# A change to a kernel

A Trainium2 kernel in Tile. Each change is traced through the code before it is run; then its result is given, and at the end why.

## The inputs

From the reference program:

~~~python
D_MODEL = 1024
BATCH = 1
SEQ = 1024
DEPTH = 1
MLA_HEADS = 8
QK_NOPE = 64
QK_ROPE = 32
V_HEAD = 64
Q_LORA = 256
KV_LORA = 128
ROPE_THETA = 10000.0
Q_BLOCK = 128
MLA_WIDTH = MLA_HEADS * V_HEAD
RWKV_HEADS = 8
RWKV_HEAD = 64
RWKV_WIDTH = RWKV_HEADS * RWKV_HEAD
DECAY_LORA = 64
A_LORA = 64
GATE_LORA = 128
GN_EPS = 64e-5
N_BRANCHES = 2
MIX_WIDTH = MLA_WIDTH + RWKV_WIDTH
FFN_HIDDEN = 2816
CONV_WIDTH = 3
NORM_EPS = 1e-6
MLA_COLS = Q_LORA + KV_LORA + QK_ROPE
RWKV_COLS = 3 * RWKV_WIDTH + A_LORA + 2 * DECAY_LORA + 2 * GATE_LORA
GATE_COLS = N_BRANCHES * D_MODEL
IN_COLS = MLA_COLS + RWKV_COLS + GATE_COLS
GLA_HEADS = 4
GLA_DK = 64
GLA_DV = 128
GLA_QK_WIDTH = GLA_HEADS * GLA_DK
GLA_WIDTH = GLA_HEADS * GLA_DV
GATE_RANK = 16
GATE_NORMALIZER = 16.0
CHUNK = 64
CONV_WIDTH_2 = D_MODEL // 2
CONV_GROUPS = 8
CONV_K = 3
MIX_WIDTH_2 = GLA_WIDTH + CONV_WIDTH_2
D_FF = int(math.ceil(8 * D_MODEL / 3 / 256) * 256)
COL_Q = GLA_QK_WIDTH
COL_K = GLA_QK_WIDTH
def setup_inputs(seed=0):
    out = dict(first_inputs(seed))
    for name, value in second_inputs(seed + 1).items():
        if name != "x":
            out[name + "_2"] = value
    return out
def setup_inputs(seed=0):
    import zlib
    import numpy as np
    out = dict(_drawn_inputs(seed))
    spreads = {}
    factors = {'q_a_norm_g': 8.0,
     'kv_a_norm_g': 8.0,
     'qn_norm_g': 8.0,
     'qr_norm_g': 8.0,
     'kn_norm_g': 8.0,
     'kr_norm_g': 8.0,
     'w2': 57.617,
     'ln_x_b': 14.53,
     'ffn_conv_b': 4.086,
     'b_gate_2': 8.0,
     'gla_norm_g_2': 24.45,
     'norm2_g_2': 5.06,
     'norm_f_g_2': 8.028,
     'a0': 6.959,
     'k_k': 5.621,
     'k_a': 5.123,
     'ln_x_g': 5.934,
     'norm_ffn_g': 2.739}
    for name, (base, spread) in spreads.items():
        noise = np.random.default_rng([zlib.crc32(name.encode()), seed]).standard_normal(out[name].shape)
        drawn = base * np.exp(spread * noise) if base else spread * noise
        out[name] = __import__('jax').numpy.asarray(drawn.astype(out[name].dtype))
    for name, factor in factors.items():
        out[name] = (out[name] * factor).astype(out[name].dtype)
    return out
~~~

## The kernel

This version passes the check below. Parts that the changes do not touch are left out, as marked.

~~~python
import math
from contextlib import ExitStack
import numpy as np
import concourse.bass as bass
import concourse.tile as tile
from concourse import mybir
from concourse.masks import make_identity
F32 = mybir.dt.float32
F32R = mybir.dt.float32r
I32 = mybir.dt.int32
AF = mybir.ActivationFunctionType
ALU = mybir.AluOpType
AX = mybir.AxisListType
P = 128
T = 1024
D = 1024
KD = D // P
NCH = 16
# ... lines 19 to 23 left out
QSCALE = 1.0 / math.sqrt(96.0)
HALF = (slice(0, 512), slice(512, 1024))
def _wt(w):
    k, c = w.shape
    return np.ascontiguousarray(w.reshape(k // P, P, c // P, P).transpose(2, 1, 0, 3).reshape(c // P, P, k))
# ... lines 29 to 34 stand in the diff
ORDER = (1, 2, 6, 5, 3, 7, 4)
GROUPS = [(0, 4), (4, 4), (8, 3)]
def _wd(w):
    t = w.reshape(NF // 2, 2, P, KD, P).transpose(3, 2, 1, 0, 4)
    return np.concatenate([np.ascontiguousarray(t[:, :, :, p0:p0 + n]).reshape(-1) for p0, n in GROUPS])
ROT = np.concatenate([np.arange(16, 32), np.arange(0, 16)])
def layout(inp):
    a = {k: np.asarray(v) for k, v in inp.items()}
    o = {}
    o["xT"] = np.ascontiguousarray(a["x"][0].T.reshape(KD, P, T))
    o["pos"] = np.ascontiguousarray(a["positions"].reshape(1, T))
    w = a["w_in"][0]
    rw = w[:, 416:2400]
    lo = rw[:, 1536:]
    order = [lo[:, 0:128], lo[:, 128:192], lo[:, 128:192], lo[:, 192:320], lo[:, 320:448]]
    for j in range(4):
        for b in range(3):
            order.append(rw[:, b * 512 + j * P: b * 512 + (j + 1) * P])
# ... lines 53 to 58 left out
    def mu(v):
        lo = v[1536:]
        parts = [lo[0:128], lo[128:192], lo[128:192], lo[192:320], lo[320:448]]
# ... lines 62 to 107 left out
    one = np.ones(32)
# ... lines 109 to 115 left out
class Prog:
    def __init__(self, nc, tc, I, O, stop=None):
        self.nc, self.tc, self.I, self.O, self.stop = nc, tc, I, O, stop
# ... lines 119 to 130 left out
    def act(self, tables, *a, **k):
        self.acts(tables)
        ins = self.nc.scalar.activation(*a, **k).ins
        self.after(ins, self.pre)
        self.tab.append(ins)
    def t(self, pool, shape, tag, dt=F32, **kw):
        return pool.tile(shape, dt, tag=tag, name=self.nm(tag), **kw)
    def v(self, name, i=0):
        o = self.voff[name] + i
        return self.vec[:, o:o + 1]
    def split(self, hi, lo, src, lo_eng=None):
        nc = self.nc
        nc.scalar.copy(hi, src)
        (lo_eng or nc.gpsimd).tensor_tensor(out=lo, in0=src, in1=hi, op=ALU.subtract)
    def wload(self, ap, n, lo_eng=None):
        raw = self.t(self.wraw, [P, 1024], "wraw")
        hi = self.t(self.wsp, [P, 1024], "whi", F32R)
        lo = self.t(self.wsp, [P, 1024], "wlo", F32R)
# ... lines 149 to 151 left out
    def mm3(self, ps, w, x, k, nk, m=P, halves=(0, 1), wcol=None):
        nc = self.nc
        whi, wlo = w
        xhi, xlo = x
# ... lines 156 to 160 left out
    def dense(self, ap, xs, w=None):
        w = w or self.wload(ap, len(xs) * P)
        ps = self.t(self.psA, [P, T], "mm")
# ... lines 164 to 166 left out
    def rstd(self, out, ss, scale, tmp, eps=None):
        nc = self.nc
        self.act(LNEXP, tmp, ss, AF.Ln, bias=(self.eps if eps is None else eps)[:ss.shape[0], :], scale=scale)
        self.act(LNEXP, out, tmp, AF.Exp, scale=-0.5)
    def consts(self, pool):
# ... lines 172 to 178 left out
        self.ident = self.t(pool, [P, P], "ident")
        make_identity(nc, self.ident)
        self.ones = self.t(pool, [P, P], "ones")
# ... lines 182 to 186 left out
        self.eps = self.t(pool, [P, 1], "eps")
# ... lines 188 to 202 left out
        V = lambda n, c: self.vec[:, self.voff[n]:self.voff[n] + c]
# ... lines 204 to 206 left out
        self.half = {}
# ... lines 208 to 218 left out
    def prologue(self):
        nc = self.nc
        self.rb = self.t(self.hp, [P, T], "rb")
        xs = []
        for k in range(KD):
# ... lines 224 to 233 left out
            sq = self.t(self.xp, [P, T], "xsq", bufs=3)
# ... lines 235 to 247 left out
        self.act(LNEXP, self.rb, tmp, AF.Exp, scale=-0.5)
# ... lines 249 to 254 left out
        nc.scalar.activation(o, u, AF.Copy, scale=self.c0[:, i:i + 1])
# ... lines 256 to 265 left out
        ps = self.dense(self.I["w_in"][i], xs, self.w0 if i == 0 else None)
# ... lines 267 to 282 left out
        nc, I, W = self.nc, self.I, self.wlo
        js = slice(j * P, (j + 1) * P)
# ... lines 285 to 297 left out
        ps = self.t(self.psA, [P, T], "mm")
        self.mmf(ps, W[0:64, 0, js], self.la[0:64])
        at = self.scr()[:, :T]
        self.act(TANH, at, ps, AF.Tanh, bias=self.half["a0"][:, j:j + 1], scale=0.5)
        sq = self.scr()[:, :T]
        nc.scalar.activation(sq, k, AF.Square, scale=self.v("k_k", j))
        ps = self.t(self.psA, [P, T], "mm")
# ... lines 305 to 308 left out
        self.act(LNEXP, rn, rn, AF.Exp, scale=-0.5)
# ... lines 310 to 319 left out
        ps = self.t(self.psA, [P, T], "mm")
# ... lines 321 to 323 left out
        nc.scalar.activation(bo, bo, AF.Identity, bias=self.v("ln_b", j))
        nc.sync.dma_start(out=self.d_bon[j], in_=bo)
        ps = self.t(self.psA, [P, T], "mm")
# ... lines 327 to 429 left out
        ps = [self.t(psum, [P, 512], f"mmf{h}") for h in range(2)]
# ... lines 431 to 444 left out
        for _ in range(n):
# ... lines 446 to 451 left out
        c3 = float(np.float32(2 * math.pi - c1 - c2))
        big = 12582912.0
        lo, hi = min(cos[0], sin[0]), max(cos[1], sin[1])
# ... lines 455 to 468 left out
        nc, I = self.nc, self.I
# ... lines 470 to 477 left out
        tq, tk = tl("tq"), tl("tk")
# ... lines 479 to 493 left out
        def ssq(u, lhsT, n, sq=None):
# ... lines 495 to 508 left out
        rb = s_()
# ... lines 510 to 513 left out
        rb = s_()
# ... lines 515 to 518 left out
        rb = s_()
# ... lines 520 to 583 left out
    def attention(self, pool, p2):
# ... lines 585 to 595 left out
        def scores(h, i):
            if i == 0:
# ... lines 598 to 601 left out
                Q = [self.t(p2, [P, T], f"q{n}", F32R) for n in range(2)]
# ... lines 603 to 608 left out
            Q, K, _ = heads[h]
            c = slice(i * P, (i + 1) * P)
            st = self.t(p2, [P, 6], "st", bufs=4)
# ... lines 612 to 625 left out
        def weighted(h, i, st, pr):
# ... lines 627 to 633 left out
            for hk in range(2):
# ... lines 635 to 638 left out
                dst = [x[:, hk * 4:hk * 4 + 4, (i % 2) * P:(i % 2 + 1) * P] for x in pt]
# ... lines 640 to 654 left out
        todo = [(h, i) for h in range(8) for i in range(8)]
# ... lines 656 to 662 left out
    def rwkv_scan(self, jj, pool, p2):
        nc = self.nc
        js = slice(2 * jj, 2 * jj + 2)
        st, ot = [], [None, None]
# ... lines 667 to 674 left out
        def block(d, q):
# ... lines 676 to 685 left out
            gs = []
            for h in range(2):
                hs = slice(h * 64, h * 64 + 64)
# ... lines 689 to 708 left out
            kv = self.t(p2, [64, 2, 2, P], f"kv{d}")
# ... lines 710 to 716 left out
        for step in range(NCH):
            for d in range(2):
                c = step if d == 0 else NCH - 1 - step
                cc = c % 2
                if step % 2 == 0:
                    blk[d], ot[d] = nxt[d], self.t(p2, [P, 2, P], f"ot{d}")
                ar, y, uv, gs, tm, kv = blk[d]
                s0, s1 = st[d][step % 2], st[d][(step + 1) % 2]
                sw = scaled(d, step % 2, c)
                U = self.t(self.psC, [P, 512], f"c{d}")
                for p in range(2):
                    nc.tensor.matmul(U[:, p * P:(p + 1) * P], ar[:, p, cc, :], s0[:, p, :], start=True, stop=True)
                ra = self.t(p2, [P, 2, P], f"ra{d}")
# ... lines 730 to 739 left out
                for h in range(2):
                    hs = slice(h * 64, h * 64 + 64)
# ... lines 742 to 749 left out
                if step % 2 == 1:
                    o4 = ot[d].rearrange("p j (h v) -> p (j h) v", v=64)
                    s, sq = self.t(p2, [P, 3, 4], f"gn{d}"), self.t(p2, [P, 4, 64], f"gq{d}")
                    by = lambda i: s[:, i, :].unsqueeze(2).broadcast_to([P, 4, 64])
# ... lines 754 to 764 left out
    def rwkv_out(self, j, each):
# ... lines 766 to 769 left out
        for d in range(2):
            ot = self.big("got").rearrange("p (i c) -> p i c", c=P)
# ... lines 772 to 774 left out
            yield
            yy = self.big("fin")
            b = []
            for h, c in enumerate(HALF):
                b = b or self.gbank()
                ps = b.pop(0)
                for i in range(4):
                    nc.tensor.transpose(ps[:, i * P:(i + 1) * P], ot[:, 4 * h + i, :], self.ident)
                nc.vector.scalar_tensor_tensor(out=yy[:, c], in0=ps, scalar=self.v("ln_g", j), in1=bo[:, c], op0=ALU.mult, op1=ALU.add)
            for h, c in enumerate(HALF):
                b = b or self.gbank()
                ps = b.pop(0)
                nc.tensor.matmul(ps, self.wlg[:, d, j * P:(j + 1) * P], gl[:, c], start=True, stop=True)
                nc.vector.tensor_tensor(out=yy[:, c], in0=ps, in1=yy[:, c], op=ALU.mult)
            ys.append(yy)
# ... lines 790 to 796 stand in the diff
        return self.t(self.PB, [P, 512], tag)
    def wparts(self, ap, n):
        raw, hi, lo = self.u("r"), self.u("w", F32R), self.u("w", F32R)
# ... lines 800 to 814 stand in the diff
        for h in range(2):
            self.nc.tensor.matmul(ps[h], lhsT, rhs[:, HALF[h]], start=True, stop=True)
        return ps
    def flip(self, src):
        ps = [self.bank(), self.bank()]
        for i in range(8):
            self.nc.tensor.transpose(ps[i // 4][:, (i % 4) * P:(i % 4 + 1) * P], src[:, i * P:(i + 1) * P], self.ident)
        return ps
    def rsqrt(self, out, ps, scale):
        nc = self.nc
        for h in range(2):
            self.act(LNEXP, out[:, HALF[h]], ps[h], AF.Ln, bias=self.eps, scale=scale)
        self.act(LNEXP, out, out, AF.Exp, scale=-0.5)
    def sigma(self, tag, i):
        g = self.u(tag)
        self.nc.sync.dma_start(out=g, in_=self.d_gate[i])
        self.act(TANH, g, g, AF.Tanh, bias=self.bgh[:, i:i + 1], scale=0.5)
        return g
    def mix(self, other):
        nc, I = self.nc, self.I
        self.wlg = self.u("k").rearrange("p (d c) -> p d c", d=2)
        ms = []
        for b, (src, wn) in enumerate(((self.d_oa, "w_oa"), (self.d_ob, "w_ob"))):
            xs = []
            for k in range(4):
                f = self.u("l")
                nc.sync.dma_start(out=f, in_=src[k])
                tag = "x" if b and k < 2 else "t"
                hi, lo = self.u(tag, F32R), self.u(tag, F32R)
                self.split(hi, lo, f, nc.vector)
                xs.append((hi, lo))
            if b == 0:
                next(other, None)
                nc.sync.dma_start(out=self.wlg, in_=I["wlo"][:, 2:4, :])
# ... lines 849 to 855 stand in the diff
                    next(other, None)
                    if j == 1:
                        t0 += [self.sigma("x", 2 * j) for j in range(4, KD)]
                else:
                    nc.gpsimd.tensor_tensor(out=g, in0=g, in1=t0[j], op=ALU.add)
                    hi, lo = self.u("x", F32R), self.u("x", F32R)
                    nc.scalar.activation(hi, g, AF.Copy, scale=0.5)
                    nc.vector.scalar_tensor_tensor(out=lo, in0=g, scalar=0.5, in1=hi, op0=ALU.mult, op1=ALU.subtract)
                    ms.append((hi, lo))
            for _ in other:
                pass
        return ms
    def squares(self, acc, x, first):
        nc = self.nc
        if first:
            nc.scalar.activation(acc, x, AF.Square)
        else:
            sq = self.u("l")
            nc.scalar.activation(sq, x, AF.Square)
            nc.vector.tensor_tensor(out=acc, in0=acc, in1=sq, op=ALU.add)
    def rbcast(self, acc):
        rb = self.u("k")
        self.rsqrt(rb, self.both(self.ones, acc), 1.0 / D)
        return rb
    def packed(self, tag, src, lo_eng):
# ... lines 881 to 913 stand in the diff
            sub(a[:, R], b[:, R], a[:, R])
            X[7].append(self.packed("x", a[:, R], nc.gpsimd if i % 2 else nc.vector))
# ... lines 916 to 921 stand in the diff
        a, b, c, d = A
        if n == 6:
            tt(out=c, in0=c, in1=d, op=ALU.add)
            tt(out=a, in0=c, in1=a, op=sub)
        elif n == 3:
            tt(out=b, in0=b, in1=a, op=sub)
# ... lines 928 to 955 stand in the diff
                    nc.scalar.activation(s, G, AF.Identity, scale=self.v("cw1", f), bias=self.v("cb", f))
                    nc.vector.scalar_tensor_tensor(out=s[:, 1:], in0=G[:, :T - 1], scalar=self.v("cw0", f), in1=s[:, 1:], op0=ALU.mult, op1=ALU.add)
# ... lines 958 to 983 stand in the diff
                m0 = s
                out(0, s[:, L])
            else:
                out(1, s[:, L])
                out(4, s[:, R])
                c = self.u("k")
                tt(nc.gpsimd, c[:, L], s[:, R], m0[:, R], ALU.subtract)
                out(5, c[:, L])
                tt(nc.gpsimd, m0[:, R], m0[:, R], m0[:, L], ALU.subtract)
                out(3, m0[:, R])
                tt(nc.gpsimd, c[:, R], s[:, R], m0[:, R], ALU.subtract)
                out(2, c[:, R])
                tt(nc.gpsimd, m0[:, L], c[:, R], s[:, L], ALU.subtract)
                out(6, m0[:, L])
    def down(self, src, wd, each):
        nc = self.nc
        tt = lambda e, o, a, b, op: e.tensor_tensor(out=o, in0=a, in1=b, op=op)
        L, R = HALF
        def load(gi, i):
            p0, n = GROUPS[gi]
            got = [[], []]
# ... lines 1005 to 1015 left out
        for gi, (p0, n) in enumerate(GROUPS):
            last, X, nxt = gi == len(GROUPS) - 1, nxt, {}
            e = n * P
            for j in range(4):
# ... lines 1020 to 1023 left out
                A = []
# ... lines 1025 to 1031 left out
                for i, k in enumerate(ORDER):
# ... lines 1033 to 1045 left out
                    elif k == 6:
                        add(nc.vector, v, ps)
                        add(nc.gpsimd, x0[:, R], v)
                    elif k == 5:
                        add(nc.vector, x0[:, R], ps)
                        add(nc.vector, x1[:, R], ps)
                    elif k == 3:
                        add(nc.vector, x0[:, R], ps)
                        if last:
                            each(j, x0)
                    elif k == 7:
                        add(nc.vector, v, ps)
                        add(nc.vector if last and j == 3 else nc.gpsimd, x1[:, R], v)
                        add(nc.gpsimd, x1[:, L], v)
                    else:
                        tt(nc.vector, x1[:, L], x1[:, L], ps, ALU.subtract)
                        if last:
                            each(j + 4, x1)
                    if not last:
                        if j == 2 and i == 0:
                            nxt.update(load(gi + 1, 0))
# ... lines 1067 to 1228 stand in the diff
        out = [self.u("x") for _ in range(KD)]
        acc2 = []
        def turned(j, x):
            for h, ps in enumerate(self.flip(x)):
                for i in range(4):
                    nc.vector.tensor_copy(out[4 * h + i][:, j * P:(j + 1) * P], ps[:, i * P:(i + 1) * P])
        late = []
        def final(j, x):
            if not acc2:
                acc2.append(self.u("k"))
            g = x
            if j == KD - 1:
                g = self.u("l")
                nc.vector.tensor_scalar(out=g, in0=x, scalar1=gf[:, j:j + 1], scalar2=None, op0=ALU.mult)
            self.squares(acc2[0], x, j == 0)
            if g is x:
                nc.scalar.activation(g, x, AF.Copy, scale=gf[:, j:j + 1])
            late.append((j, g))
            if j:
                turned(*late.pop(0))
        self.down(self.d_x1, I["wd_2"], final)
        turned(*late.pop(0))
        ps = self.bank()
# ... lines 1252 to 1262 left out
    def body(self):
        nc, tc, I = self.nc, self.tc, self.I
        pool = lambda n, b=1, side=None, **kw: tc.tile_pool(name=n, bufs=b, side=side, reuse_waits="tile", **kw)
        PS = bass.MemoryType.PSUM
        with ExitStack() as ctx:
            dr = ctx.enter_context(tc.tile_pool(name="dr", bufs=1, space=bass.MemoryType.DRAM))
            dt = lambda n, s, d=F32: setattr(self, n, self.t(dr, s, n, d))
            dt("d_gate", [16, P, T])
            for n in ("d_ar", "d_bk"):
                dt(n, [4, 2, P, NCH, P])
            dt("d_n", [4, 2, P, T])
            dt("d_x", [4, 2, P, T])
            dt("d_y", [4, 2, P, NCH, 64])
            dt("d_v", [4, 64, NCH, P])
            dt("d_bon", [4, P, T])
            dt("d_ot", [4, 2, P, 8, P])
            dt("d_oa", [4, P, T])
            dt("d_ob", [4, P, T])
            dt("d_x1", [8, P, T])
# ... lines 1282 to 1288 stand in the diff
            dt("d_k", [8, 2, 64, T])
            dt("d_kr", [2, 64, T])
            keep = ctx.enter_context(pool("keep"))
            self.consts(keep)
            A, w1 = ExitStack(), ExitStack()
# ... lines 1294 to 1296 left out
            self.hp = A.enter_context(pool("hp"))
            self.wraw = A.enter_context(pool("wraw", 2))
            self.wsp = A.enter_context(pool("wsp", 2))
            with pool("xp", 6) as self.xp:
                xs = self.prologue()
            self.fp = (A.enter_context(pool("fraw", 1)), A.enter_context(pool("fsp", 1)), A.enter_context(pool("fo", 1)), fps)
# ... lines 1303 to 1305 left out
            self.wlo = self.t(self.r1k, [P, 2, 512], "wlora")
            nc.sync.dma_start(out=self.wlo, in_=I["wlo"][:, 0:2, :])
# ... lines 1308 to 1339 left out
            with pool("at2", 2, side="right") as p2, pool("gn", side="right") as gn, pool("at", side="right") as p1, \
# ... lines 1341 to 1347 left out
                store = lambda j, x: nc.sync.dma_start(out=self.d_ob[j], in_=x)
                chain = lambda *js: (x for j in js for x in self.rwkv_out(j, store))
                done = iter(())
                with pool("rs") as p3, pool("rs2", 2) as p4, pool("psB2", 1, space=PS) as self.psB, pool("psC2", 1, space=PS) as self.psC:
                    for j in range(2):
# ... lines 1353 to 1358 left out
                        done = chain(2 * j, 2 * j + 1)
# ... lines 1360 to 1372 left out
def kernel(**inputs):
# ... lines 1374 to 1377 left out
    I = {n: nc.dram_tensor(n, a.shape, mybir.dt.from_np(a.dtype), kind="ExternalInput").ap() for n, a in arrays.items()}
# ... lines 1379 to 1383 left out
~~~

## The check

Each version is built for the chip and then run in the instruction-level simulator with its race detector on. The run must end, and the outputs must be finite and agree with the reference within bounds. A version can fail by a data race, a semaphore race, a deadlock, NaN or inf, wrong values, a read of memory that it has not written, or a refusal by the build. The simulator fills memory that was never written with NaN and refuses most reads of bytes that still belong to an earlier tile. Tile gives a tile its slot at its first write; tiles of one tag take their slots in the order in which the code first writes them, while other ready work may be reordered; a deadlock over slots is found when the kernel is built.

## Change 1, to the kernel above

~~~diff
--- before.py
+++ after.py
@@ -29,6 +29,7 @@
 def _cols(v):
     return v.reshape(-1, P).T
 GN0 = 5
+MS = (0, 1, 4, 5, 6, 7, 2, 3)
 LNEXP = "natural_log_exp_and_others"
 TANH = "exp_and_others"
 SILU = "silu_and_others"
@@ -790,7 +791,7 @@
         nc.gpsimd.tensor_tensor(out=ys[0], in0=ys[0], in1=ys[1], op=ALU.add)
         each(j, ys[0])
         yield
-    SLOTS = {"r": 3, "w": 5, "l": 3, "t": 8, "k": 2, "x": 28}
+    SLOTS = {"r": 3, "w": 4, "l": 4, "t": 8, "k": 2, "x": 28}
     def u(self, tag, dt=F32):
         return self.t(self.U[tag], [P, T], tag, dt)
     def bank(self, tag="b"):
@@ -800,15 +801,19 @@
         self.nc.sync.dma_start(out=raw[:, :n], in_=ap)
         self.split(hi[:, :n], lo[:, :n], raw[:, :n])
         return hi, lo
-    def dense2(self, ap, xs, m=P):
+    def dense2(self, aps, xs, order=None):
         nk = len(xs)
-        whi, wlo = self.wparts(ap, nk * m)
-        ps = [self.bank("d"), self.bank("d")]
-        for k, (xhi, xlo) in enumerate(xs):
-            c = slice(k * m, (k + 1) * m)
-            for n, (a, b) in enumerate(((whi, xhi), (whi, xlo), (wlo, xhi))):
-                for h in range(2):
-                    self.nc.tensor.matmul(ps[h][:m], a[:, c], b[:, HALF[h]], start=(k == 0 and n == 0), stop=(k == nk - 1 and n == 2))
+        order = order or (range(nk),)
+        ws, ps = [self.wparts(ap, nk * P) for ap in aps], [[self.bank("d"), self.bank("d")] for _ in aps]
+        for ks in order:
+            for (whi, wlo), p in zip(ws, ps):
+                for k in ks:
+                    xhi, xlo = xs[k]
+                    c = slice(k * P, (k + 1) * P)
+                    for n, (a, b) in enumerate(((whi, xhi), (whi, xlo), (wlo, xhi))):
+                        for h in range(2):
+                            self.nc.tensor.matmul(p[h], a[:, c], b[:, HALF[h]], start=(k == order[0][0] and n == 0),
+                                                  stop=(k == order[-1][-1] and n == 2))
         return ps
     def both(self, lhsT, rhs):
         ps = [self.bank(), self.bank()]
@@ -849,7 +854,7 @@
                 t0 = [self.sigma("x", 2 * j) for j in range(4)]
             for j in range(KD):
                 g = t0[j] if b == 0 else self.sigma("l", 2 * j + 1)
-                for h, ps in enumerate(self.dense2(I[wn][j], xs)):
+                for h, ps in enumerate(self.dense2([I[wn][j]], xs)[0]):
                     c = HALF[h]
                     nc.vector.scalar_tensor_tensor(out=g[:, c], in0=g[:, c], scalar=1.0, in1=ps, op0=ALU.add, op1=ALU.mult)
                 if b == 0:
@@ -881,33 +886,19 @@
         o = self.u(tag, F32R)
         self.split(o[:, HALF[0]], o[:, HALF[1]], src, lo_eng)
         return o
-    def residual(self, ms, w, src, dst, gname):
-        nc = self.nc
-        acc = self.u("k")
-        xg, X = [], {n: [] for n in ORDER}
+    def operands(self, X, a, b):
+        sub = lambda o, a, b: self.nc.vector.tensor_tensor(out=o, in0=a, in1=b, op=ALU.subtract)
+        L, R = HALF
+        X[1].append(self.packed("x", a[:, L], self.nc.vector))
+        X[2].append(self.packed("x", b[:, L], self.nc.vector))
+        sub(a[:, L], a[:, R], a[:, L])
+        X[5].append(self.packed("x", a[:, L], self.nc.vector))
+        sub(a[:, L], b[:, R], a[:, L])
+        X[6].append(self.packed("x", a[:, L], self.nc.gpsimd))
+    def operands2(self, X, xg):
+        nc = self.nc
         sub = lambda o, a, b: nc.vector.tensor_tensor(out=o, in0=a, in1=b, op=ALU.subtract)
         L, R = HALF
-        for i in range(4):
-            pair = []
-            for j in (i, i + 4):
-                x = self.u("l")
-                nc.sync.dma_start(out=x, in_=src[j])
-                for h, ps in enumerate(self.dense2(w[j], ms)):
-                    nc.vector.tensor_tensor(out=x[:, HALF[h]], in0=ps, in1=x[:, HALF[h]], op=ALU.add)
-                nc.sync.dma_start(out=dst[j], in_=x)
-                g = self.u("t")
-                nc.scalar.activation(g, x, AF.Copy, scale=self.v(gname, j))
-                self.squares(acc, x, j == 0)
-                pair.append(g)
-            a, b = pair
-            X[1].append(self.packed("x", a[:, L], nc.vector))
-            X[2].append(self.packed("x", b[:, L], nc.vector))
-            sub(a[:, L], a[:, R], a[:, L])
-            X[5].append(self.packed("x", a[:, L], nc.vector))
-            sub(a[:, L], b[:, R], a[:, L])
-            X[6].append(self.packed("x", a[:, L], nc.gpsimd))
-            xg.append((a, b))
-        rb = self.rbcast(acc)
         for i, (a, b) in enumerate(xg):
             X[3].append(self.packed("x", b[:, R], nc.gpsimd if i % 2 else nc.vector))
         for i, (a, b) in enumerate(xg):
@@ -916,6 +907,29 @@
         for i, (a, b) in enumerate(xg):
             sub(b[:, L], a[:, L], b[:, L])
             X[4].append(self.packed("x", b[:, L], nc.gpsimd if i % 2 else nc.vector))
+    def residual(self, ms, w, src, dst, gname, order):
+        nc = self.nc
+        acc = self.u("k")
+        xg, X = [], {n: [] for n in ORDER}
+        for i in range(4):
+            js, x, pair = (i, i + 4), [self.u("l"), self.u("l")], []
+            for n, j in enumerate(js):
+                nc.sync.dma_start(out=x[n], in_=src[j])
+            if i == 0:
+                got = self.dense2([w[j] for j in js], ms, order)
+            for n, j in enumerate(js):
+                ps = got[n] if i == 0 else self.dense2([w[j]], ms)[0]
+                for h in range(2):
+                    nc.vector.tensor_tensor(out=x[n][:, HALF[h]], in0=ps[h], in1=x[n][:, HALF[h]], op=ALU.add)
+                nc.sync.dma_start(out=dst[j], in_=x[n])
+                g = self.u("t")
+                nc.scalar.activation(g, x[n], AF.Copy, scale=self.v(gname, j))
+                self.squares(acc, x[n], j == 0)
+                pair.append(g)
+            self.operands(X, *pair)
+            xg.append(pair)
+        rb = self.rbcast(acc)
+        self.operands2(X, xg)
         return X, rb
     def factor(self, n, A):
         tt, sub = self.nc.vector.tensor_tensor, ALU.subtract
@@ -928,28 +942,53 @@
         elif n == 7:
             tt(out=a, in0=d, in1=a, op=sub)
         return {1: a, 2: b, 6: a, 5: c, 3: b, 7: a, 4: d}[n]
+    def seven(self, X, wa, wb, first, late="d", extra=(), step=None):
+        nc = self.nc
+        tt = lambda o, a, b, op: nc.vector.tensor_tensor(out=o, in0=a, in1=b, op=op)
+        L, R = HALF
+        ra, rb = self.u("r"), self.u("r")
+        nc.sync.dma_start(out=ra, in_=wa)
+        nc.sync.dma_start(out=rb, in_=wb)
+        A, W = (ra[:, L], ra[:, R], rb[:, L], rb[:, R]), {}
+        ps, done = {}, set()
+        G, V, v = self.u("t"), self.u("t"), self.t(self.U["v"], [P, 512], "v")
+        steps = [("p1", (1,), lambda: nc.scalar.copy(v, ps[1])),
+                 ("c11", (2, "p1"), lambda: tt(G[:, L], ps[2], v, ALU.add)),
+                 ("u2", (6, "c11"), lambda: tt(v, ps[6], v, ALU.add)),
+                 ("u4", (5, "u2"), lambda: tt(G[:, R], ps[5], v, ALU.add)),
+                 ("c12", (3, "u4"), lambda: tt(G[:, R], ps[3], G[:, R], ALU.add)),
+                 ("u3", (7, "u4"), lambda: tt(v, ps[7], v, ALU.add)),
+                 ("c22", (5, "u3"), lambda: tt(V[:, R], ps[5], v, ALU.add)),
+                 ("c21", (4, "u3"), lambda: tt(V[:, L], v, ps[4], ALU.subtract))]
+        steps += [(n, need, lambda go=go: go(G)) for n, need, go in extra]
+        plan = [(n, range(4)) for n in ORDER]
+        if first:
+            plan = [(n, ks) for ks in ((0, 1), (2,), (3,)) for n in ORDER[:4]] + plan[4:]
+        for n, ks in plan:
+            if ks[0] == 0:
+                W[n] = (self.packed("w", self.factor(n, A), nc.gpsimd), X[n])
+                ps[n] = self.bank(late if n in (2, 5, 7) else "d")
+            w, x = W[n]
+            for k in ks:
+                c, d = slice(k * P, (k + 1) * P), slice(512 + k * P, 512 + (k + 1) * P)
+                for i, (a, b) in enumerate(((c, L), (c, R), (d, L))):
+                    nc.tensor.matmul(ps[n], w[:, a], x[k][:, b], start=(k == 0 and i == 0), stop=(k == 3 and i == 2))
+            if ks[-1] == 3:
+                done.add(n)
+            for name, need, go in steps:
+                if name not in done and all(x in done for x in need):
+                    go()
+                    done.add(name)
+            if step:
+                step()
+        return G, V
     def hidden(self, X, rb, wg, wu, conv):
         nc = self.nc
         tt = lambda e, o, a, b, op: e.tensor_tensor(out=o, in0=a, in1=b, op=op)
         L, R = HALF
         for f in range(NF):
-            rg, ru = self.u("r"), self.u("r")
-            nc.sync.dma_start(out=rg, in_=wg[f])
-            nc.sync.dma_start(out=ru, in_=wu[f])
-            A, W = (rg[:, L], rg[:, R], ru[:, L], ru[:, R]), {}
-            ps, done = {}, set()
-            ta, tb, G, V = (self.u("t") for _ in range(4))
-            p1, u2, u4, u3 = ta[:, L], ta[:, R], tb[:, L], tb[:, R]
-            steps = [("p1", (1,), lambda: nc.scalar.copy(p1, ps[1])),
-                     ("c11", (2, "p1"), lambda: tt(nc.vector, G[:, L], ps[2], p1, ALU.add)),
-                     ("u2", (6, "p1"), lambda: tt(nc.vector, u2, ps[6], p1, ALU.add)),
-                     ("u4", (5, "u2"), lambda: tt(nc.vector, u4, ps[5], u2, ALU.add)),
-                     ("c12", (3, "u4"), lambda: tt(nc.vector, G[:, R], ps[3], u4, ALU.add)),
-                     ("u3", (7, "u2"), lambda: tt(nc.vector, u3, ps[7], u2, ALU.add)),
-                     ("c22", (5, "u3"), lambda: tt(nc.vector, V[:, R], ps[5], u3, ALU.add)),
-                     ("c21", (4, "u3"), lambda: tt(nc.vector, V[:, L], u3, ps[4], ALU.subtract)),
-                     ("act", ("c11", "c12"), lambda: act())]
-            def act():
+            got = []
+            def act(G):
                 tt(nc.vector, G, G, rb, ALU.mult)
                 s = self.u("t") if conv else G
                 if conv:
@@ -958,26 +997,9 @@
                     nc.vector.scalar_tensor_tensor(out=s[:, :T - 1], in0=G[:, 1:], scalar=self.v("cw2", f), in1=s[:, :T - 1], op0=ALU.mult, op1=ALU.add)
                 self.act(SILU, s, s, AF.Silu)
                 nc.gpsimd.tensor_tensor(out=s, in0=s, in1=rb, op=ALU.mult)
-                W["s"] = s
-            plan = [(n, range(4)) for n in ORDER]
-            if f == 0:
-                plan = [(n, ks) for ks in ((0, 1), (2,), (3,)) for n in ORDER[:4]] + plan[4:]
-            for n, ks in plan:
-                if ks[0] == 0:
-                    W[n] = (self.packed("w", self.factor(n, A), nc.gpsimd), X[n])
-                    ps[n] = self.bank("b" if n in (2, 5, 7) else "d")
-                w, x = W[n]
-                for k in ks:
-                    c, d = slice(k * P, (k + 1) * P), slice(512 + k * P, 512 + (k + 1) * P)
-                    for i, (a, b) in enumerate(((c, L), (c, R), (d, L))):
-                        nc.tensor.matmul(ps[n], w[:, a], x[k][:, b], start=(k == 0 and i == 0), stop=(k == 3 and i == 2))
-                if ks[-1] == 3:
-                    done.add(n)
-                for name, need, go in steps:
-                    if name not in done and all(x in done for x in need):
-                        go()
-                        done.add(name)
-            s = W["s"]
+                got.append(s)
+            G, V = self.seven(X, wg[f], wu[f], f == 0, "b", [("act", ("c11", "c12"), act)])
+            s = got[0]
             tt(nc.vector, s, V, s, ALU.mult)
             out = lambda i, x: nc.sync.dma_start(out=self.d_m[f // 2, :, i, :], in_=x)
             if f % 2 == 0:
@@ -1067,162 +1089,218 @@
                         if j == 3 and i in (1, 3, 5):
                             nxt.update(load(gi + 1, i + 1))
             o += KD * P * 2 * e
-    def block2(self, xs, rb):
+    def block2(self, X, rb):
         nc, I = self.nc, self.I
         W = I["w_in_2"]
+        L, R = HALF
+        tt = lambda e, o, a, b, op: e.tensor_tensor(out=o, in0=a, in1=b, op=op)
         cmask = self.t(self.gs, [P, P], "cmask", bufs=1)
         nc.vector.memset(cmask, 0.0)
         for b in range(2):
             nc.vector.tensor_copy(cmask[b * 64:b * 64 + 64, b * 64:b * 64 + 64], self.gmask[0][b * 64:b * 64 + 64, 64:128])
-        def proj(i, o):
-            for h, ps in enumerate(self.dense2(W[i], xs)):
-                nc.vector.tensor_tensor(out=o[:, HALF[h]], in0=ps, in1=rb[:, HALF[h]], op=ALU.mult)
-        a = self.u("k")
-        for h, ps in enumerate(self.dense2(I["w_a_2"], xs, m=16)):
-            nc.vector.tensor_tensor(out=a[:16, HALF[h]], in0=ps[:16], in1=rb[:16, HALF[h]], op=ALU.mult)
         wgu = self.t(self.gs, [16, 256], "wgu", bufs=1)
         nc.scalar.dma_start(out=wgu, in_=I["w_gu_2"])
-        for h in range(4):
-            g = self.u("t")
-            proj(8 + h, g)
-            self.act(SILU, g, g, AF.Silu)
-            nc.sync.dma_start(out=self.d_g2[h], in_=g)
-        late = []
-        for i in range(2):
-            self.gla(i, proj, a, wgu, cmask, late)
-            for j in (2 * i, 2 * i + 1):
-                cc, u = self.u("t"), self.u("t")
-                proj(16 + j, cc)
-                proj(20 + j, u)
-                nc.gpsimd.tensor_tensor(out=u, in0=u, in1=cc, op=ALU.mult)
-                nc.scalar.activation(cc, u, AF.Copy, scale=self.v("c22", j))
-                nc.vector.scalar_tensor_tensor(out=cc[:, 1:], in0=u[:, :T - 1], scalar=self.v("c21", j), in1=cc[:, 1:], op0=ALU.mult, op1=ALU.add)
-                nc.vector.scalar_tensor_tensor(out=cc[:, 2:], in0=u[:, :T - 2], scalar=self.v("c20", j), in1=cc[:, 2:], op0=ALU.mult, op1=ALU.add)
-                b = self.u("t")
-                proj(12 + j, b)
-                nc.gpsimd.tensor_tensor(out=b, in0=b, in1=cc, op=ALU.mult)
-                nc.sync.dma_start(out=self.d_mx[j], in_=b)
-        ms = []
-        for j in range(6):
-            f = self.u("l")
-            nc.sync.dma_start(out=f, in_=self.d_mx[j])
+        a = self.u("k")
+        units = []
+        def step():
+            while units and next(units[0], self) is self:
+                units.pop(0)
+        def proj(i, j, first=False):
+            got = self.seven(X, W[i], W[j], first, extra=[("rb", ("c11", "c12"), lambda G: tt(nc.vector, G, G, rb, ALU.mult))], step=step)
+            tt(nc.vector, got[1], got[1], rb, ALU.mult)
+            return got
+        def kept(dst, x):
+            nc.sync.dma_start(out=dst, in_=x)
+        def ranks():
+            w = self.wparts(I["w_a_2"], P)
+            parts = [[(k, X[1][k]) for k in range(4)] + [(4 + k, X[2][k]) for k in range(4)],
+                     [(k, X[n][k]) for k in range(4) for n in (1, 5)] + [(4 + k, X[3][k]) for k in range(4)]]
+            for h, todo in enumerate(parts):
+                ps = self.bank("d")
+                for n, (k, x) in enumerate(todo):
+                    for m, (q, c) in enumerate(((0, L), (0, R), (1, L))):
+                        nc.tensor.matmul(ps[:16], w[q][:, k * 16:k * 16 + 16], x[:, c], start=(n == 0 and m == 0),
+                                         stop=(n == len(todo) - 1 and m == 2))
+                tt(nc.vector, a[:16, HALF[h]], ps[:16], rb[:16, HALF[h]], ALU.mult)
+        def silu(i):
+            for n, x in enumerate(proj(8 + 2 * i, 9 + 2 * i)):
+                e = self.u("t")
+                self.act(LNEXP, e, x, AF.Exp, scale=-1.0)
+                self.act(LNEXP, e, e, AF.Ln, bias=1.0)
+                self.act(LNEXP, e, e, AF.Exp, scale=-1.0)
+                tt(nc.vector, x, x, e, ALU.mult)
+                kept(self.d_g2[2 * i + n], x)
+        def conv(j):
+            u, c = proj(16 + j, 20 + j)
+            tt(nc.vector, u, u, c, ALU.mult)
+            nc.scalar.activation(c, u, AF.Copy, scale=self.v("c22", j))
+            nc.vector.scalar_tensor_tensor(out=c[:, 1:], in0=u[:, :T - 1], scalar=self.v("c21", j), in1=c[:, 1:], op0=ALU.mult, op1=ALU.add)
+            nc.vector.scalar_tensor_tensor(out=c[:, 2:], in0=u[:, :T - 2], scalar=self.v("c20", j), in1=c[:, 2:], op0=ALU.mult, op1=ALU.add)
+            kept(self.d_cv[j], c)
+        def gated(i):
+            out = []
+            for n, b in enumerate(proj(12 + 2 * i, 13 + 2 * i)):
+                c = self.u("t")
+                nc.sync.dma_start(out=c, in_=self.d_cv[2 * i + n])
+                tt(nc.vector, b, b, c, ALU.mult)
+                out.append(b)
+            return out
+        def store(dst, n0, got):
+            for n, x in enumerate(got):
+                kept(dst[n0 + n], x)
+        store(self.d_qk, 0, proj(0, 2, True))
+        ranks()
+        store(self.d_gv, 0, proj(4, 5))
+        units += [self.gla(0, h, a, wgu, cmask) for h in range(2)]
+        silu(0)
+        store(self.d_qk, 2, proj(1, 3))
+        store(self.d_gv, 2, proj(6, 7))
+        units += [self.gla(1, h, a, wgu, cmask) for h in range(2)]
+        silu(1)
+        conv(0)
+        conv(1)
+        store(self.d_mx, 0, gated(0))
+        conv(2)
+        conv(3)
+        last = gated(1)
+        while units:
+            step()
+        ms = [None] * KD
+        for j in MS:
+            f = last[j - 2] if j in (2, 3) else self.u("l")
+            if j not in (2, 3):
+                nc.sync.dma_start(out=f, in_=self.d_mx[j])
             hi, lo = self.u("x", F32R), self.u("x", F32R)
             self.split(hi, lo, f, nc.vector)
-            ms.append((hi, lo))
-        for o in late:
-            hi, lo = self.u("x", F32R), self.u("x", F32R)
-            self.split(hi, lo, o, nc.vector)
-            ms.append((hi, lo))
+            ms[j] = (hi, lo)
         return ms
-    def gla(self, i, proj, a, wgu, cmask, late):
-        nc = self.nc
-        la, e, cum = self.u("t"), self.u("t"), self.u("t")
-        l3 = la.rearrange("p (c t) -> p c t", t=64)
-        e3 = e.rearrange("p (c t) -> p c t", t=64)
-        for h, ps in enumerate(self.both(wgu[:, i * P:(i + 1) * P], a[:16])):
-            nc.scalar.activation(e[:, HALF[h]], ps, AF.Abs, bias=self.v("bg2", i))
-            nc.vector.tensor_scalar(out=l3[:, h * 8:h * 8 + 8, :], in0=ps.rearrange("p (c t) -> p c t", t=64), scalar1=self.v("bg2", i),
-                                    scalar2=0.0, op0=ALU.add, op1=ALU.min)
+    def gla(self, i, hf, a, wgu, cmask):
+        nc = self.nc
+        H, (L, R) = HALF[hf], HALF
+        by = lambda x: x.rearrange("p (c t) -> p c t", t=64)
+        qk, vv = self.u("t"), self.u("l")
+        nc.sync.dma_start(out=qk.rearrange("p (n t) -> p n t", n=2), in_=self.d_qk[2 * i:2 * i + 2, :, H].rearrange("n p t -> p n t"))
+        nc.sync.dma_start(out=vv.rearrange("p (n t) -> p n t", n=2), in_=self.d_gv[2 * i:2 * i + 2, :, H].rearrange("n p t -> p n t"))
+        q, k = qk[:, L], qk[:, R]
+        s = self.u("l")
+        la, e = s[:, L], s[:, R]
+        ps = self.bank()
+        nc.tensor.matmul(ps, wgu[:, i * P:(i + 1) * P], a[:16, H], start=True, stop=True)
+        nc.scalar.activation(e, ps, AF.Abs, bias=self.v("bg2", i))
+        nc.vector.tensor_scalar(out=la, in0=ps, scalar1=self.v("bg2", i), scalar2=0.0, op0=ALU.add, op1=ALU.min)
         self.act(LNEXP, e, e, AF.Exp, scale=-1.0)
         self.act(LNEXP, e, e, AF.Ln, bias=1.0)
-        nc.vector.tensor_tensor(out=l3, in0=l3, in1=e3, op=ALU.subtract)
-        nc.gpsimd.tensor_scalar(out=l3, in0=l3, scalar1=1.0 / 16, scalar2=None, op0=ALU.mult)
-        c3 = cum.rearrange("p (c t) -> p c t", t=64)
-        mask = self.u("l")
-        nc.gpsimd.memset(mask, 1.0)
-        nc.gpsimd.memset(mask[:, 0::64], 0.0)
-        nc.vector.tensor_tensor_scan(out=cum, data0=mask, data1=la, initial=0.0, op0=ALU.mult, op1=ALU.add)
-        self.act(LNEXP, e3, c3, AF.Exp)
-        dk = self.t(self.gs, [P, NCH], "dec")
-        nc.gpsimd.tensor_copy(dk, e3[:, :, 63])
-        q = self.u("t")
-        proj(i, q)
+        nc.vector.tensor_tensor(out=la, in0=la, in1=e, op=ALU.subtract)
+        nc.gpsimd.tensor_scalar(out=la, in0=la, scalar1=1.0 / 16, scalar2=None, op0=ALU.mult)
+        yield
+        s2 = self.u("l")
+        cum, kd = s2[:, L], s2[:, R]
+        c3 = by(cum)
+        for c in range(8):
+            nc.vector.tensor_tensor_scan(out=c3[:, c, :], data0=self.ones[:, 0:64], data1=by(la)[:, c, :], initial=0.0, op0=ALU.mult, op1=ALU.add)
+        self.act(LNEXP, e, cum, AF.Exp)
+        dk = self.t(self.gs, [P, 8], "dec")
+        nc.gpsimd.tensor_copy(dk, by(e)[:, :, 63])
+        yield
         nc.vector.scalar_tensor_tensor(out=q, in0=q, scalar=0.125, in1=e, op0=ALU.mult, op1=ALU.mult)
-        k = self.u("t")
-        proj(2 + i, k)
-        kd = self.u("t")
-        w3 = kd.rearrange("p (c t) -> p c t", t=64)
-        nc.vector.tensor_tensor(out=w3, in0=c3[:, :, 63:64].broadcast_to([P, NCH, 64]), in1=c3, op=ALU.subtract)
-        self.act(LNEXP, w3, w3, AF.Exp)
+        nc.vector.tensor_tensor(out=by(kd), in0=c3[:, :, 63:64].broadcast_to([P, 8, 64]), in1=c3, op=ALU.subtract)
+        self.act(LNEXP, kd, kd, AF.Exp)
         nc.vector.tensor_tensor(out=kd, in0=k, in1=kd, op=ALU.mult)
-        en = self.u("t")
-        self.act(LNEXP, en.rearrange("p (c t) -> p c t", t=64), c3, AF.Exp, scale=-1.0)
-        nc.gpsimd.tensor_tensor(out=k, in0=k, in1=en, op=ALU.mult)
-        kst = self.u("x")
-        for h, ps in enumerate(self.flip(kd)):
-            nc.scalar.copy(kst[:, HALF[h]], ps)
-        vtm = []
-        for e in range(2):
-            v, t_ = self.u("l"), self.u("x")
-            proj(4 + 2 * i + e, v)
-            for h, ps in enumerate(self.flip(v)):
-                nc.scalar.copy(t_[:, HALF[h]], ps)
-            vtm.append(t_)
-        S = [x.rearrange("p (c v) -> p c v", v=P) for x in (self.u("x"), self.u("x"))]
-        st = lambda c: S[c // 8][:, c % 8, :]
-        nc.gpsimd.memset(st(0), 0.0)
-        for c in range(NCH - 1):
+        self.act(LNEXP, cum, cum, AF.Exp, scale=-1.0)
+        nc.gpsimd.tensor_tensor(out=k, in0=k, in1=cum, op=ALU.mult)
+        yield
+        kv, vo = self.u("t"), self.u("t")
+        turned = []
+        for src, dst in ((kd, kv[:, L]), (vv[:, L], kv[:, R]), (vv[:, R], vo[:, L])):
+            ps = self.bank()
+            for m in range(4):
+                nc.tensor.transpose(ps[:, m * P:(m + 1) * P], src[:, m * P:(m + 1) * P], self.ident)
+            nc.scalar.copy(dst, ps)
+            turned.append(dst)
+            yield
+        kst, vtm = turned[0], turned[1:]
+        S = self.u("t").rearrange("p (c v) -> p c v", v=P)
+        if hf == 0:
+            nc.gpsimd.memset(S[:, 0, :], 0.0)
+            self.carry = self.t(self.gs, [P, P], "carry", bufs=1)
+        else:
+            nc.gpsimd.tensor_copy(S[:, 0, :], self.carry)
+        for c in range(8 if hf == 0 else 7):
             n, r = c // 2, slice((c % 2) * 64, (c % 2) * 64 + 64)
-            kv = self.bank()
-            for e in range(2):
-                nc.tensor.matmul(kv[e * 64:e * 64 + 64, 0:P], kst[r, n * P + e * 64:n * P + e * 64 + 64], vtm[e][r, n * P:n * P + P],
-                                 start=True, stop=True)
-            nc.vector.scalar_tensor_tensor(out=st(c + 1), in0=st(c), scalar=dk[:, c:c + 1], in1=kv[:, 0:P], op0=ALU.mult, op1=ALU.add)
-        for e in range(2):
-            hs = slice(e * 64, e * 64 + 64)
-            o = self.u("x")
-            for half in range(2):
-                pq = self.bank()
-                for m in range(4):
-                    n = 4 * half + m
-                    tk, to = slice(n * P, (n + 1) * P), slice(m * P, (m + 1) * P)
-                    pc = self.bank()
-                    nc.tensor.matmul(pc[:, 0:P], k[hs, tk], q[hs, tk], start=True, stop=True)
-                    g = self.t(self.gs, [P, P], "gsc")
-                    nc.vector.tensor_tensor(out=g, in0=pc[:, 0:P], in1=cmask, op=ALU.mult)
-                    nc.tensor.matmul(pq[:, to], vtm[e][:, tk], g, start=True, stop=False)
-                    for u in range(2):
-                        c = 2 * n + u
-                        nc.tensor.matmul(pq[:, m * P + u * 64:m * P + u * 64 + 64], st(c)[hs], q[hs, c * 64:c * 64 + 64], start=False, stop=(u == 1))
-                nc.scalar.copy(o[:, HALF[half]], pq)
-            sq = self.u("l")
-            nc.gpsimd.tensor_tensor(out=sq, in0=o, in1=o, op=ALU.mult)
-            self.rsqrt(sq, self.both(self.ones, sq), 1.0 / P)
-            nc.vector.scalar_tensor_tensor(out=o, in0=o, scalar=self.v("glag"), in1=sq, op0=ALU.mult, op1=ALU.mult)
+            if c % 4 == 0:
+                ps = self.bank()
+            p = ps[:, (c % 4) * P:(c % 4 + 1) * P]
+            for h in range(2):
+                nc.tensor.matmul(p[h * 64:h * 64 + 64], kst[r, n * P + h * 64:n * P + h * 64 + 64], vtm[h][r, n * P:n * P + P], start=True, stop=True)
+            if c % 4 == 3 or c == 6 and hf == 1:
+                for d in range(c // 4 * 4, c + 1):
+                    nc.vector.scalar_tensor_tensor(out=S[:, d + 1, :] if d < 7 else self.carry, in0=S[:, d, :], scalar=dk[:, d:d + 1],
+                                                   in1=ps[:, (d % 4) * P:(d % 4 + 1) * P], op0=ALU.mult, op1=ALU.add)
+                yield
+        gg = self.u("l")
+        nc.sync.dma_start(out=gg.rearrange("p (n t) -> p n t", n=2), in_=self.d_g2[2 * i:2 * i + 2, :, H].rearrange("n p t -> p n t"))
+        for h in range(2):
+            hs = slice(h * 64, h * 64 + 64)
+            pc = self.bank()
             g = self.u("l")
-            nc.sync.dma_start(out=g, in_=self.d_g2[2 * i + e])
-            nc.vector.tensor_tensor(out=o, in0=o, in1=g, op=ALU.mult)
-            if i == 0:
-                nc.sync.dma_start(out=self.d_mx[4 + e], in_=o)
-            else:
-                late.append(o)
+            for m in range(4):
+                tk = slice(m * P, (m + 1) * P)
+                nc.tensor.matmul(pc[:, tk], k[hs, tk], q[hs, tk], start=True, stop=True)
+            g3 = g[:, L].rearrange("p (m t) -> p m t", t=P)
+            nc.vector.tensor_tensor(out=g3, in0=pc.rearrange("p (m t) -> p m t", t=P), in1=cmask.unsqueeze(1).broadcast_to([P, 4, P]), op=ALU.mult)
+            yield
+            pq = self.bank()
+            for m in range(4):
+                tk = slice(m * P, (m + 1) * P)
+                nc.tensor.matmul(pq[:, tk], vtm[h][:, tk], g[:, tk], start=True, stop=False)
+                for u in range(2):
+                    c = 2 * m + u
+                    nc.tensor.matmul(pq[:, c * 64:c * 64 + 64], S[:, c, :][hs], q[hs, c * 64:c * 64 + 64], start=False, stop=(u == 1))
+            o = g[:, R]
+            nc.scalar.copy(o, pq)
+            nc.gpsimd.tensor_tensor(out=g[:, L], in0=o, in1=o, op=ALU.mult)
+            yield
+            ps = self.bank()
+            nc.tensor.matmul(ps, self.ones, g[:, L], start=True, stop=True)
+            self.act(LNEXP, g[:, L], ps, AF.Ln, bias=self.eps, scale=1.0 / P)
+            self.act(LNEXP, g[:, L], g[:, L], AF.Exp, scale=-0.5)
+            nc.vector.scalar_tensor_tensor(out=o, in0=o, scalar=self.v("glag"), in1=g[:, L], op0=ALU.mult, op1=ALU.mult)
+            nc.vector.tensor_tensor(out=o, in0=o, in1=gg[:, HALF[h]], op=ALU.mult)
+            nc.sync.dma_start(out=self.d_mx[4 + 2 * i + h][:, H], in_=o)
+            yield
     def back(self, other):
         nc, I = self.nc, self.I
         ms = self.mix(other)
-        X, rb = self.residual(ms, I["w_merge"], I["xT"], self.d_x1, "g_ffn")
+        X, rb = self.residual(ms, I["w_merge"], I["xT"], self.d_x1, "g_ffn", ((0, 1, 2, 3, 4, 5), (6,), (7,)))
         self.hidden(X, rb, I["wg"], I["wu"], True)
-        xs, acc = {}, []
+        acc, xg = [], {}
+        X2 = {n: [] for n in ORDER}
         def operand(j, x):
             nc.sync.dma_start(out=self.d_x2[j], in_=x)
-            g = self.v("g1_2", j)
-            hi, lo = self.u("x", F32R), self.u("x", F32R)
-            nc.scalar.activation(hi, x, AF.Copy, scale=g)
-            nc.vector.scalar_tensor_tensor(out=lo, in0=x, scalar=g, in1=hi, op0=ALU.mult, op1=ALU.subtract)
             if not acc:
                 acc.append(self.u("k"))
+            g = self.u("l") if j == KD - 1 else x
+            if g is not x:
+                nc.scalar.activation(g, x, AF.Copy, scale=self.v("g1_2", j))
             self.squares(acc[0], x, j == 0)
-            xs[j] = (hi, lo)
+            if g is x:
+                nc.scalar.activation(g, x, AF.Copy, scale=self.v("g1_2", j))
+            xg[j] = g
+            if j > 3:
+                self.operands(X2, xg[j - 4], g)
         self.down(self.d_x1, I["wd"], operand)
         if self.stop == "ffn1":
             nc.sync.dma_start(out=self.O["x"], in_=self.d_x2)
             return
-        ms = self.block2([xs[j] for j in range(KD)], self.rbcast(acc[0]))
+        rb = self.rbcast(acc[0])
+        self.operands2(X2, [(xg[j], xg[j + 4]) for j in range(4)])
+        ms = self.block2(X2, rb)
         if self.stop == "b2":
             for j in range(KD):
                 for n in range(2):
                     nc.sync.dma_start(out=self.O["m"][(j + 4) % 8, n], in_=ms[j][n].bitcast(F32))
             return
-        X, rb = self.residual(ms, I["w_out_2"], self.d_x2, self.d_x1, "g2_2")
+        X, rb = self.residual(ms, I["w_out_2"], self.d_x2, self.d_x1, "g2_2", (MS[:4], MS[4:6], MS[6:]))
         self.hidden(X, rb, I["wg_2"], I["wu_2"], False)
         gf = self.t(self.gs, [P, KD], "gf", bufs=1)
         nc.scalar.dma_start(out=gf, in_=I["gfin"])
@@ -1282,7 +1360,9 @@
             dt("d_x2", [8, P, T])
             dt("d_m", [NF // 2, P, 7, 512])
             dt("d_g2", [4, P, T])
-            dt("d_mx", [6, P, T])
+            dt("d_mx", [KD, P, T])
+            for n in ("d_qk", "d_gv", "d_cv"):
+                dt(n, [4, P, T])
             dt("d_gl", [2, P, T])
             dt("d_vt", [8, P, 512])
             dt("d_q", [8, 2, P, T])
~~~

### Trace

1. Hunks in order.
- `MS`: a permutation of 0..7.
- `SLOTS`: "w" 5→4, "l" 3→4.
- `dense2`: a list of weights, two "d" banks and two "w" tiles each, k in `order`.
- `mix`: call adapted.
- `operands`, `operands2`: cut out of `residual`, tag "x".
- `residual`: two "l" tiles per pair, a double `dense2` at i=0.
- `seven`: cut out of `hidden`, a [P,512] tile from `self.U["v"]`, two "t" tiles, banks "d" or `late`.
- `hidden`: calls `seven` with "b".
- `block2`: projections by `seven`, `ranks`, silu by Exp/Ln, spills to `d_qk`, `d_gv`, `d_cv`.
- `gla`: a generator per half, four chunks per "b" bank, `carry`.
- `back`: `operand` scales in place and feeds `operands`.
- `body`: `d_mx` 6→8, three new DRAM tiles.

2. `dense2` and `residual`. At i=0 two weights hold 4 "w" tiles (4 slots), 2 "r" (3 slots) and 4 "d" banks. The `bufs` of `PB` is left out. With order (0,1,4,5),(6,7),(2,3), start falls on k=0,n=0 and stop on k=3,n=2, each k once, and each bank holds one group. "l" holds `x[0]`, `x[1]`, `sq`: 3 of 4. Closed.

3. `U["v"]`. `SLOTS` has no key "v". The lines that build `U`, and the lines where `down` gets its own `v` and its "w" tiles, are left out. The verdict does not rest on them.

4. `seven`, reuse of `v`. Is P1 overwritten before `c11` reads it? `u2` now needs `"c11"`. Is U2 overwritten before `u4` reads it? `u3` needs `"u4"`. So G[L]=P2+P1, G[R]=P3+P5+U2, V[R]=P5+U3, V[L]=U3−P4, the old sums. With `first` and late="d", banks 1,2,6,5 are live together (4), with 4 "w" tiles. Afterwards bank 5 stays until `c22` while 3 and 7 pass: at most 2 or 3 live. Each `tt` has one PSUM input, on VectorE.

5. `operand` and `ranks`. `down` calls in order 0,4,1,5,2,6,3,7, so `xg[j - 4]` exists at j>3. The store to `d_x2[j]` and `squares` read x before the in-place scale, and Tile tracks that write-after-read. "x" count: 16 + 12 = 28 of 28, all freed after the last `proj`; `gla` now takes no "x", and `ms` is allocated after the drain. In `ranks`, half 0 uses X[1]=a[L], X[2]=b[L]. Half 1 uses X[1]+X[5]=a[L]+(a[R]−a[L])=a[R] and X[3]=b[R]. Weight columns end at 7·16+16=128=P. "k" holds `rb` and `a`, 2 of 2. The values agree.

6. Does a unit read DRAM before it is written? A unit yields 3 + 3 + 2 + 6 = 14 times, and each `proj` without `first` makes 7 `step` calls.
- Unit (0,0): calls 1–14. `d_qk[0:2]`, `d_gv[0:2]` are stored before the units are added. The `gg` load comes at call 9, and `silu(0)` (calls 1–7) has stored `d_g2[0:2]` by then.
- Unit (0,1): calls 15–28.
- Unit (1,0): starts at call 29; `d_qk[2:4]` is stored after call 14, `d_gv[2:4]` after 21, `d_g2[2:4]` after 28.
- Unit (1,1): calls 43–56.
`d_cv[0:2]` precede `gated(0)`, `d_cv[2:4]` precede `gated(1)`. `d_mx[2]`, `d_mx[3]` are never written, and `if j not in (2, 3)` skips their load. `d_mx[4..7]` get both halves. Every read has its writer ahead of it.

7. Slots under interleaving. "t": a unit holds `qk`, `kv`, `vo`, `S` (4); `silu` holds G, V, `e` (3); `gated` holds two b and `c` (3). Peak 7 of 8. "l": `vv`, `s`, `s2` (3), all dead after the transposes, then `gg` and `g`. No "b" bank is held over a `yield`: `ps`, `pc`, `pq` are consumed first. `carry` (bufs=1) is written at d=7 of hf=0 and copied in hf=1 before the next is made. No cycle appears.

8. `gla` indices. hf=0 writes S[1..7] and `carry`; hf=1 runs c=0..6 and at `c == 6` writes S[5..7]. `pq[:, c * 64:...]` equals m·128+u·64. A `start=True` at m clears the bits of the bank, but group m−1 has ended by then. The per-chunk scan with `ones` and initial 0 equals the masked scan. `pc` takes four matmuls with the same `hs`, so one row tile. In `silu`, exp(−ln(1+exp(−x))) is the sigmoid, and overflow would need x below about −88. Nothing fails here.

9. The state loop, bank by bank. `if c % 4 == 0: ps = self.bank()`, `r = slice((c % 2) * 64, ...)`, and `matmul(p[h * 64:h * 64 + 64], kst[r, ...], vtm[h][r, ...])`. The Trainium skill, "TensorE: Matmul & The Clock Gate", states that the row tile follows the start partition of the operands and the column tile that of the output, and that matmuls in distinct row groups run concurrently. First bank:
- c=0, h=0: tile (0,0), partitions 0–63, columns 0–127.
- c=0, h=1: tile (0,64), partitions 64–127, columns 0–127.
- c=1, h=0: tile (64,0), partitions 0–63, columns 128–255.
- c=1, h=1: tile (64,64), partitions 64–127, columns 128–255.
- c=2 returns to row 0 (columns 256–383), c=3 to row 64 (384–511).
The second bank (c=4..7, or 4..6) repeats this.

10. Is anything placed between c=0 and c=1? The old code took `kv = self.bank()` for each c, so both writes into a bank had the same `r`, and the change of row tile came with a change of PSUM tile. That separation is removed. The VectorE read now comes only at `c % 4 == 3`, there is no `yield` inside the four chunks, and c=1 reads the same `kst` and `vtm` as c=0, so it needs no new wait. Tile gives two TensorE instructions queue order only, which does not cover different row tiles in one bank. The Trainium skill, "PSUM — Partial Sum Buffer", states that different row tiles may not access one bank at the same time, that software must synchronise them, and that two such writes of one tiling mode into one bank and quadrant raise the collision error at four or more columns. Here both are 64×64 tiles, 128 columns wide, sharing quadrants 0–1 (h=0) or 2–3 (h=1). The matmul of c=1, h=1 directly follows its neighbours in this pattern, and that of c=2, h=0 (row 0) follows c=1 (row 64) as well. The writes are unordered in one bank.

11. Weighing. Steps 2 and 4–8 close on printed lines; step 3 leaves unseen lines open, which could stop the build earlier if `U` lacked "v". The one fault shown by the printed code is step 10, present on every schedule, first met in unit (0,0) at call 7, during `silu(0)`, at c=1. The forecast is a PSUM bank conflict between row tiles 0 and 64, reported as a data race.

Verdict before the run: it fails with a data race (chance of passing: 22 in 100).

### Result

The version failed with a data race.

~~~text
PsumBankConflict: PSUM bank conflict (core 0): PE WRITE(b_3143_18255) and the earlier PE WRITE(b_3143_18255) both use PSUM bank 4, partitions 0-31, and nothing orders them: the earlier instruction is PE instruction #9576 and engine PE is only synchronized with PE instructions through #9563. PSUM collision: two Tensor Engine matmuls from different row tiles (stationary operands at SBUF partitions 0 and 64, tiling mode 64x64) write the same PSUM bank quadrant (partitions 0-63 and 0-63) without ordering. The PE array runs different row tiles of one tiling mode concurrently; on trn2 this is NRT error 1004 (PSUM_COLLISION) at 4 or more fp32 columns per matmul and silently wrong sums at 1-2 columns.
Prior Instruction I-18256 :  PE Matmult wait:S[Activation_49]>=1417 out=[dt.float32@b_3143_18255_set:[[512, 64], [1, 128]]] in=[dt.float32@t_3130_18177_set+512:[[1024, 64], [1, 128]], dt.float32@t_3130_18177_set:[[1024, 64], [1, 64]]] start_tensor_calc=True stop_tensor_calc=True tile_size=(64, 64) tile_position=(0, 0) 
Current Instruction I-18258 :  PE Matmult out=[dt.float32@b_3143_18255_set+128:[[512, 64], [1, 128]]] in=[dt.float32@t_3130_18177_set+66048:[[1024, 64], [1, 128]], dt.float32@t_3130_18177_set+65536:[[1024, 64], [1, 64]]] start_tensor_calc=True stop_tensor_calc=True tile_size=(64, 64) tile_position=(64, 0) 
~~~

## Trying a fix

Steps 9 and 10 found it: I-18256 is c=0, h=0 at tile_position (0, 0), I-18258 is c=1, h=0 at (64, 0), output offset 128, both in b_3143_18255. Each row tile needs its own PSUM tile, so even and odd chunks are separated.

~~~diff
--- before.py
+++ after.py
@@ -1229,6 +1229,6 @@
             n, r = c // 2, slice((c % 2) * 64, (c % 2) * 64 + 64)
             if c % 4 == 0:
-                ps = self.bank()
-            p = ps[:, (c % 4) * P:(c % 4 + 1) * P]
+                ps = [self.bank(), self.bank()]
+            p = ps[c % 2][:, (c % 4) * P:(c % 4 + 1) * P]
             for h in range(2):
                 nc.tensor.matmul(p[h * 64:h * 64 + 64], kst[r, n * P + h * 64:n * P + h * 64 + 64], vtm[h][r, n * P:n * P + P], start=True, stop=True)
@@ -1236,5 +1236,5 @@
                 for d in range(c // 4 * 4, c + 1):
                     nc.vector.scalar_tensor_tensor(out=S[:, d + 1, :] if d < 7 else self.carry, in0=S[:, d, :], scalar=dk[:, d:d + 1],
-                                                   in1=ps[:, (d % 4) * P:(d % 4 + 1) * P], op0=ALU.mult, op1=ALU.add)
+                                                   in1=ps[d % 2][:, (d % 4) * P:(d % 4 + 1) * P], op0=ALU.mult, op1=ALU.add)
                 yield
         gg = self.u("l")
~~~

Each bank now receives only row 0 or only row 64, and every read picks the same bank and columns as its write. Two "b" banks are live, as in `both` and `flip`, and neither outlives its `yield`. `pc` and `pq` keep one 64-row tile per bank. Remaining risk: the first failure stopped the run, so later race or accuracy faults may still show; the printed bank count makes a slot deadlock unlikely. Chance of passing: 84 in 100.

The patched version passed the check.

The pass confirms that separate banks for row tiles 0 and 64 cure the fault; the patched version was not run on a chip. Four chunks now take two banks, half the columns of each unused. The forecast's "`pc` and `pq` keep one 64-row tile per bank" is false for `pq`, which also takes the full-height `vtm[h][:, tk]`. Its "printed bank count" is a guess: the `bufs` of `PB` is left out.

## Why change 1 failed

The deciding rule is in the message and in the Trainium skill, "PSUM — Partial Sum Buffer", which agree: writes from different row tiles of one tiling mode to one bank and quadrant must be synchronised by software. At these 128 columns a chip would raise error 1004 (not run). Before the change, `kv = self.bank()` for each chunk kept the two row tiles in different PSUM tiles.

The trace in hindsight. Steps 9 and 10 decided it and foresaw the pair that the message reports. One sentence of step 10 is too wide: the VectorE read comes not only at `c % 4 == 3` but also at `c == 6 and hf == 1`; that is the second bank of hf=1, so the verdict is not touched.

Step 3 (`U["v"]`), step 2 (`bufs` of `PB`), the "x" count of step 5 and the slot counts of step 7 rested partly on left-out lines, so the sentence of step 11 that steps 2 and 4–8 close on printed lines is too strong. The failing run reached the simulator, so the name exists and the build found no slot deadlock. The message does not name the unit, so "call 7" of unit (0,0) is likely, and the recount of yields supports it. The trace named no second fault, and the patched version showed none.

To carry over. When a change packs several matmul outputs into one PSUM bank, list the start partition and the tiling mode of each matmul's operands. If matmuls of one tiling mode start at different partitions, as at 0 and 64, while their outputs share a 32-partition quadrant of the bank, each row tile needs its own bank, or a wait or an explicit drain between the writes.
